# A change to a kernel

A Trainium2 kernel in raw Bass. Each change is traced through the code before it is run; then its result is given, and at the end why.

## The inputs

From the reference program:

~~~python
D_MODEL = 1024
BATCH = 1
SEQ = 256
DEPTH = 2
N_A = DEPTH // 2
N_B = DEPTH - N_A
N_DENSE = (DEPTH + 1) // 2
N_MOE = DEPTH // 2
HEAD_DIM = 128
N_HEADS_A = D_MODEL // HEAD_DIM
N_KV_HEADS_A = 2
GROUP_A = N_HEADS_A // N_KV_HEADS_A
N_IDX_HEADS = 8
IDX_DIM = 64
MAX_TOPK = 256
N_HEADS_B = D_MODEL // HEAD_DIM
ROPE_THETA = 500000.0
ROT_FRAC = 4
Q_BLOCK = 128
NORM_EPS = 1e-6
D_FF = 2816
N_EXPERTS = 8
TOP_K_EXPERTS = 2
A_Q = N_HEADS_A * HEAD_DIM
A_K = N_KV_HEADS_A * HEAD_DIM
A_V = N_KV_HEADS_A * HEAD_DIM
A_QI = N_IDX_HEADS * IDX_DIM
A_KI = IDX_DIM
A_WI = N_IDX_HEADS
A_IN = A_Q + A_K + A_V + A_QI + A_KI + A_WI
A_SPLITS = (A_Q, A_Q + A_K, A_Q + A_K + A_V, A_Q + A_K + A_V + A_QI, A_Q + A_K + A_V + A_QI + A_KI)
KV_B = 2 * N_HEADS_B * HEAD_DIM
kernel_name = "yoco_dsa_stickbreaking_moe_block"
_drawn_inputs = setup_inputs
def setup_inputs(seed: int = 0) -> dict:
    key = jax.random.key(seed)
    ks = iter(jax.random.split(key, 32))
    def w(shape, fan_in):
        return jax.random.normal(next(ks), shape, jnp.float32) * (fan_in ** -0.5)
    def gain(shape):
        return 1.0 + 0.02 * jax.random.normal(next(ks), shape, jnp.float32)
    return {
        "x": jax.random.normal(next(ks), (BATCH, SEQ, D_MODEL), jnp.float32),
        "a_norm_w": gain((N_A, D_MODEL)),
        "a_w_in": w((N_A, D_MODEL, A_IN), D_MODEL),
        "a_q_norm_w": gain((N_A, HEAD_DIM)),
        "a_k_norm_w": gain((N_A, HEAD_DIM)),
        "a_w_out": w((N_A, A_Q, D_MODEL), A_Q),
        "kv_norm_w": gain((D_MODEL,)),
        "kv_w": w((D_MODEL, KV_B), D_MODEL),
        "b_norm_w": gain((N_B, D_MODEL)),
        "b_w_q": w((N_B, D_MODEL, N_HEADS_B * HEAD_DIM), D_MODEL),
        "b_w_out": w((N_B, N_HEADS_B * HEAD_DIM, D_MODEL), N_HEADS_B * HEAD_DIM),
        "ffn_norm_w": gain((DEPTH, D_MODEL)),
        "dense_w_gate_up": w((N_DENSE, D_MODEL, 2 * D_FF), D_MODEL),
        "dense_w_down": w((N_DENSE, D_FF, D_MODEL), D_FF),
        "moe_router_w": w((N_MOE, D_MODEL, N_EXPERTS), D_MODEL),
        "moe_w_gate_up": w((N_MOE, N_EXPERTS, D_MODEL, 2 * D_FF), D_MODEL),
        "moe_w_down": w((N_MOE, N_EXPERTS, D_FF, D_MODEL), D_FF),
    }
def setup_inputs(seed=0):
    import zlib
    import numpy as np
    out = dict(_drawn_inputs(seed))
    spreads = {}
    factors = {'a_q_norm_w': 3.475, 'a_k_norm_w': 3.697, 'kv_norm_w': 2.736, 'b_norm_w': 3.362}
    for name, (base, spread) in spreads.items():
        noise = np.random.default_rng([zlib.crc32(name.encode()), seed]).standard_normal(out[name].shape)
        drawn = base * np.exp(spread * noise) if base else spread * noise
        out[name] = __import__('jax').numpy.asarray(drawn.astype(out[name].dtype))
    for name, factor in factors.items():
        out[name] = (out[name] * factor).astype(out[name].dtype)
    return out
~~~

## The kernel

This version passes the check below. Parts that the changes do not touch are left out, as marked.

~~~python
import concourse.bass as bass
from concourse import mybir
from concourse.alu_op_type import AluOpType as ALU
from contextlib import ExitStack
P = 128
TOK = 256
NT = TOK // P
DM = 1024
KD = DM // P
HD = 128
NH = 8
NKV = 2
# ... lines 13 to 19 left out
STEPS = F // FSTEP
NEXP = 8
SLOTS = 96
CHUNKS = -(-TOK // SLOTS)
JOBS = NEXP * CHUNKS
# ... lines 25 to 30 left out
NO_SLOT = -1.0e4
K_ID, K_BEFORE, K_AFTER, K_ONES, K_IMASK, K_SLOT, K_COS, K_SIN = 0, 128, 256, 384, 512, 768, 864, 896
K_EPS, K_ROW, K_TOKEN = 928, 929, 945
K_END = 947
NORM_A, NORM_F0, NORM_F1, NORM_KV, NORM_B = range(5)
T_IN, T_OUT, T_DENSE = 0, 5, 7
T_BQ, T_BK, T_BV, T_BO = T_DENSE + STEPS, T_DENSE + STEPS + 2, T_DENSE + STEPS + 4, T_DENSE + STEPS + 6
# ... lines 38 to 40 left out
def program(nc, x, a_norm_w, a_w_in, a_q_norm_w, a_k_norm_w, a_w_out, kv_norm_w, kv_w, b_norm_w,
# ... lines 42 to 45 left out
    AX = mybir.AxisListType
    ctx = ExitStack()
    with ctx:
        def sb(name, shape, dt=f32):
            return ctx.enter_context(nc.sbuf_tensor(name, shape, dt))
        def sem(name):
            return ctx.enter_context(nc.semaphore(name))
# ... lines 53 to 59 left out
        h = sb("h", [P, NT, DM])
        u = sb("u", [P, NT, DM])
        uT_hi = sb("uT_hi", [P, KD, TOK], f32r)
        uT_lo = sb("uT_lo", [P, KD, TOK], f32r)
# ... lines 64 to 71 stand in the diff
        nw = sb("nw", [P, 5 * KD])
        qk_w = sb("qk_w", [P, 2, HD])
        router = sb("router", [P, KD, NEXP])
        mean_sq = sb("mean_sq", [P, 4, NT, 2])
        rs = sb("rs", [P, 4, NT])
        one_out = sb("one_out", [1, 1])
# ... lines 78 to 81 left out
        rt = sb("rt", [P, 10, NT, NEXP])
        slot_of = sb("slot_of", [P, NT, JOBS + 1])
        gate_of = sb("gate_of", [P, NT, JOBS + 1])
        n_last_job = sb("n_last_job", [P, 1], i32)
# ... lines 86 to 91 left out
        ident, before, after = cst[:, K_ID:K_ID + P], cst[:, K_BEFORE:K_BEFORE + P], cst[:, K_AFTER:K_AFTER + P]
        ones, imask = cst[:, K_ONES:K_ONES + P], cst[:, K_IMASK:K_IMASK + 2 * P]
        eps = cst[:, K_EPS:K_EPS + 1]
        slot_no = cst[:, K_SLOT:K_SLOT + SLOTS]
# ... lines 96 to 119 left out
        bias = [take(128), take(256)]
# ... lines 121 to 132 left out
        d_raw = work[:, 1024:2048].rearrange("p (b f c) -> p b f c", b=2, f=2)
        d_hi = hid_hi[:, :].rearrange("p (f c) -> p f c", f=2)
        d_lo = hid_lo[:, :].rearrange("p (f c) -> p f c", f=2)
        m_hid = work[0:SLOTS, 0:1024].rearrange("p (b c) -> p b c", b=2)
# ... lines 137 to 143 stand in the diff
        m_u_lo = uT_lo[:, :, :].rearrange("p k t -> p (k t)")[:, 0:KD * SLOTS]
        m_hT_hi = hid_hi[:, 0:4 * SLOTS].rearrange("p (f c) -> p f c", f=4)
        m_hT_lo = hid_lo[:, 0:4 * SLOTS].rearrange("p (f c) -> p f c", f=4)
        y_first = u
        m_x = u[0:SLOTS, 0, :]
        y_second = up_ring[:, (T_MOE + 7) % RING, 0:NT * DM].rearrange("p (t c) -> p t c", t=NT)
        pair = [ctx.enter_context(nc.psum_tensor(f"pair{i}", [P, 1024], f32)) for i in range(4)]
        tile_bank = (0, 1, 7)
        bank = [pair[i // 2][:, 512 * (i % 2):512 * (i % 2) + 512] for i in range(8)]
        consts_in, x_in, rows_in, qkw_in, router_in = (sem(n) for n in
            ("consts_in", "x_in", "rows_in", "qkw_in", "router_in"))
        first_in = sem("first_in")
        up_in = [sem(f"up_in{s}") for s in range(RING)]
# ... lines 157 to 163 stand in the diff
        uT_ps, uT_h, uT_l = sem("uT_ps"), sem("uT_h"), sem("uT_l")
        proj_ps, proj_sb = sem("proj_ps"), sem("proj_sb")
# ... lines 166 to 172 left out
        res_ps = sem("res_ps")
        dve_chain = sem("dve_chain")
        silu_done, hid_raw, hid_h, hid_l = sem("silu_done"), sem("hid_raw"), sem("hid_h"), sem("hid_l")
        bk_sb, bq_sb = sem("bk_sb"), sem("bq_sb")
# ... lines 177 to 185 stand in the diff
        e_gather, e_u, e_u_h, e_u_l = sem("e_gather"), sem("e_u"), sem("e_u_h"), sem("e_u_l")
        e_scatter, e_added, out_done = sem("e_scatter"), sem("e_added"), sem("out_done")
# ... lines 188 to 192 left out
        u_ready, u_out, m_x_in, e_token_ps, e_token = (sem(n) for n in ("u_ready", "u_out", "m_x_in", "e_token_ps", "e_token"))
# ... lines 194 to 330 left out
        def _(pe):
            def uT_blocks(n):
                src = h if n in (0, 3) else u
                for t in range(NT):
                    if n == 0:
                        pe.wait_ge(x_in, 16 * NT)
                    elif n == 3:
                        pe.wait_ge(h_done, 11 + t)
                    else:
                        pe.wait_ge(u_done, NT * (n - 1) + t + 1)
                    for k in range(KD):
                        c = 256 * (k % 2) + P * t
                        mm = pe.transpose(bank[4 + k // 2][:, c:c + P], src[:, t, P * k:P * k + P], ident)
                        if t == NT - 1 and k % 2 == 1:
                            mm.then_inc(uT_ps, 1)
            def product(ps, a_hi, a_lo, b_hi, b_lo, start, stop, shared=False):
                pe.matmul(ps, a_hi, b_hi, start=start, stop=False, skip_group_check=shared)
                pe.matmul(ps, a_hi, b_lo, start=False, stop=False, skip_group_check=shared)
                return pe.matmul(ps, a_lo, b_hi, start=False, stop=stop, skip_group_check=shared)
            def token_columns(n, t, ps, cols=512):
                hi, lo = (buffer(b, n, 4 * cols).rearrange("p (k c) -> p k c", k=4) for b in (up_hi, up_lo))
                for j in range(4):
                    k = 4 * (n % 2) + j
# ... lines 354 to 362 stand in the diff
                        if t == 0 and n % 2 == 1:
                            mm.then_inc(res_ps, 1)
                    mm.then_inc(up_used, 1)
            pe.wait_ge(consts_in, 16)
            pe.wait_ge(rows_in, 16 * 4)
            pe.transpose(bank[0][:, 0:5 * KD], norm_rows[:, :], ident[0:5 * KD, 0:5 * KD]).then_inc(nw_ps, 1)
            uT_blocks(0)
            def project(j, halves=(0, 1)):
                cols = IN_COLS[j][1]
                for n in (2 * j + half for half in halves):
                    pe.wait_ge(up_l, n + 1)
                    if n < 2:
                        pe.wait_ge(uT_l, 2 * n + 2)
# ... lines 376 to 384 left out
                    mm.then_inc(up_used, 1)
# ... lines 386 to 516 left out
            def values(m):
# ... lines 518 to 525 left out
                mm.then_inc(up_used, 1)
# ... lines 527 to 538 left out
            values(3)
            sticks_after(3)
# ... lines 541 to 574 stand in the diff
                mm.then_inc(e_gather, 1)
            def tile_free(k, i):
# ... lines 577 to 582 left out
                elif tile >= 3 and tile % 2 == 1:
                    pe.wait_ge(e_silu, k * GROUPS + (seen + tile // 2))
                elif tile >= 4:
# ... lines 586 to 592 stand in the diff
                hi, lo = (buffer(b, p, 2048).rearrange("p (k c) -> p k c", k=4) for b in (up_hi, up_lo))
                for j in range(4):
                    c = slice(SLOTS * (4 * p + j), SLOTS * (4 * p + j + 1))
                    mm = product(bank[tile_bank[i % STEPS % 3]][0:SLOTS, :], m_u_hi[:, c], m_u_lo[:, c],
                                 hi[:, j, :], lo[:, j, :], p == 0 and j == 0, p == 1 and j == 3)
                mm.then_inc(up_used, 1)
# ... lines 599 to 606 left out
            def expert_dn(k, i):
                for f in range(2):
# ... lines 609 to 611 left out
                    if i % STEPS == 0 and f == 0:
                        pe.wait_ge(e_y_act, k + (i // STEPS + 1))
                        pe.wait_ge(e_y_dve, k + (i // STEPS + 1))
# ... lines 615 to 621 left out
            def iteration(k, i, last=False):
# ... lines 623 to 629 left out
                if i == 6 and last:
                    pe.wait_ge(e_pick, k + 1)
                    pe.wait_ge(e_u, k + 1)
# ... lines 633 to 637 left out
                if i == 5 and not last:
                    pe.wait_ge(e_u, k + 1)
                    slot_tokens(k + 1)
                if i >= DN_LATE and (i - DN_LATE < STEPS or not last):
                    expert_dn(k, i - DN_LATE)
# ... lines 643 to 650 stand in the diff
                job(k)
            pe.wait_ge(jobs_known, 1)
            last_job = pe.value_load(n_last_job[0:1, 0:1], min_val=NEXP - 1, max_val=JOBS - 1)
# ... lines 654 to 658 left out
            for half in range(2):
                pe.wait_ge((e_y_act, e_y_dve)[half], last_job + 2)
                c = slice(512 * half, 512 * half + 512)
                pe.matmul(pair[2][:, c], m_pickT[:, 0:P], m_y[:, c], start=True, stop=True).then_inc(e_scatter, 1)
            for half in range(2):
                c = slice(512 * half, 512 * half + 512)
                pe.matmul(pair[0][:, c], m_pickT[:, P:TOK], m_y[:, c], start=True, stop=True).then_inc(e_scatter, 1)
        @block.scalar
        def _(act):
            for r, w in ((NORM_A, a_norm_w), (NORM_F0, ffn_norm_w), (NORM_KV, kv_norm_w.unsqueeze(0))):
                n = KD * w.shape[0]
                act.dma_start(norm_rows[KD * r:KD * r + n, :], w.rearrange("l (k c) -> (l k) c", c=P)).then_inc(rows_in, 16)
            act.dma_start(qk_w[:, 0, :], a_q_norm_w[0].partition_broadcast(P)).then_inc(qkw_in, 16)
            act.dma_start(qk_w[:, 1, :], a_k_norm_w[0].partition_broadcast(P)).then_inc(qkw_in, 16)
            act.dma_start(router[:, :, :], moe_router_w[0].rearrange("(k p) e -> p k e", p=P)).then_inc(router_in, 16)
            def copy(out_, in_, scale=1.0):
                return act.activation(out_, in_, ACT.Copy, scale=scale)
            def up_piece(n):
# ... lines 677 to 680 left out
                if n >= 2:
                    act.wait_ge(up_used, n - 1)
                cols = piece_cols(n)
                copy(buffer(up_hi, n, 4 * cols), raw_piece(n, cols)).then_inc(up_h, 1)
            def dn_piece(n):
                if n % 2 == 0:
                    act.wait_ge(dn_in[(n // 2) % RING], dn_arrived(n // 2))
# ... lines 688 to 705 stand in the diff
                for t in range(NT):
                    act.wait_ge(ms_done, NT * n + t + 1)
                    act.activation(rs[:, n, t:t + 1], rs[:, n, t:t + 1], ACT.Sqrt).then_inc(root_done, 1)
            def uT_part(ready, norm):
                for b in range(4):
                    act.wait_ge(uT_ps, ready + b + 1)
                    for k in (2 * b, 2 * b + 1):
                        c = 256 * (k % 2)
                        e = copy(uT_hi[:, k, :], bank[4 + b][:, c:c + TOK], nw[:, KD * norm + k:KD * norm + k + 1])
                    e.then_inc(uT_h, 1)
            def output_part(n, ps):
                act.wait_ge(o_ps, n + 1)
                copy(uT_hi[:, 4 * (n % 2):4 * (n % 2) + 4, :], pair[ps][:, :].rearrange("p (i t) -> p i t", i=4)).then_inc(o_h, 1)
# ... lines 719 to 737 left out
            def qk_root_mean(g):
                act.wait_ge(proj_sb, (6, 8, 10)[g])
                for m, (t, i, v) in enumerate(heads(g)):
                    e = act.activation(sq[:, HD * m:HD * m + HD], v, ACT.Square, scale=HD ** -0.5,
                                       accum_out=qk_rs[:, g, t, i:i + 1])
# ... lines 743 to 770 left out
            for n in range(2):
                copy(qiT[:, 2 * n:2 * n + 2, :], bank[4 + n].rearrange("p (j t) -> p j t", j=2)).then_inc(idx_T_sb, 1)
            copy(kiT, bank[6][:, 0:TOK]).then_inc(idx_T_sb, 1)
# ... lines 774 to 781 left out
            qk_root_mean(1)
# ... lines 783 to 790 stand in the diff
                copy(dst, ps.rearrange("p (i t) -> p i t", i=2)).then_inc(qk_T_sb, 1)
# ... lines 792 to 800 left out
            for g in range(3):
                act.wait_ge(probT_ps, g + 1)
                if g == 0:
                    copy(probT[:, :, 0:P], pair[0][:, :].rearrange("p (i s) -> p i s", i=8)).then_inc(probT_sb, 1)
                else:
                    copy(probT[:, 4 * (g - 1):4 * g, P:], pair[g][:, :].rearrange("p (i s) -> p i s", i=4)).then_inc(probT_sb, 1)
# ... lines 807 to 814 left out
            for i in range(STEPS):
# ... lines 816 to 821 left out
                gate = pair[i % 2][:, :].rearrange("p (f c) -> p f c", f=2)[:, :, 0:TOK]
# ... lines 823 to 860 left out
            def values_copy(half):
                for t in range(NT):
                    if t == 0:
                        act.wait_ge(v_ps, half + 1)
                    else:
                        act.wait_ge(up_used, 2 * (T_BV + half + 1))
                    copy(v_b[:, t, 512 * half:512 * half + 512], bank[6 + t]).then_inc(v_sb, 1)
# ... lines 868 to 883 left out
            up_piece(2 * T_BO + 2)
            up_piece(2 * T_BO + 3)
            def up_half(k, i, p):
                if p == 0:
# ... lines 888 to 902 stand in the diff
                act.wait_ge(up_used, job_piece(T_MOE, 0, 0, k))
                copy(m_u_hi, m_u).then_inc(e_u_h, 1)
            def dn_step(k, i):
                for p in range(2):
# ... lines 907 to 909 left out
                    copy(buffer(dn_hi, p, DM), ffn_dn((STEPS + i % STEPS) % RING)[:, p, :]).then_inc(dn_h, 1)
            def silu_step(k, g):
                act.wait_ge(up_used, job_piece(T_MOE, STEPS * (g // GROUPS) + 2 * (g % GROUPS), 2, k))
# ... lines 913 to 915 left out
            def hidden_step(k, g):
                act.wait_ge(e_hT, k * GROUPS + (g + 1))
                n = hidden_blocks(g)
                copy(m_hT_hi[:, 0:n, :], bank[6][:, 0:n * SLOTS].rearrange("p (f c) -> p f c", f=n)).then_inc(e_hT_h, 1)
            def result(k):
                act.wait_ge(dn_used, job_piece(STEPS, STEPS, 0, k))
                act.wait_ge(y_saved, k + 1)
                copy(m_y[:, 0:512], bank[2][0:SLOTS, :]).then_inc(e_y_act, 1)
            def iteration(k, i, last=False):
# ... lines 925 to 939 left out
                if i == 7 and last:
                    act.wait_ge(e_pickT, 1)
                    copy(m_pickT, bank[5][0:SLOTS, 0:TOK]).then_inc(e_pickT_sb, 1)
            def job(k, last=False):
# ... lines 944 to 950 stand in the diff
                job(k)
            act.wait_ge(jobs_known, 1)
            last_job = act.value_load(n_last_job[0:1, 0:1], min_val=NEXP - 1, max_val=JOBS - 1)
# ... lines 954 to 958 left out
        def _(pool):
# ... lines 960 to 971 left out
            pool.memset(m_y, 0.0).then_inc(y_zero, 1)
            pool.wait_ge(y_zero, 1)
            pool.dma_start(y_rows[(NEXP - 1) * SLOTS:, :].rearrange("(j s) c -> s j c", s=SLOTS),
                           m_y.unsqueeze(1).to_broadcast([SLOTS, JOBS - NEXP + 1, DM])).then_inc(y_cleared, 16)
# ... lines 976 to 993 left out
            for t in range(NT):
                pool.wait_ge(u_ready, t + 1)
                pool.dma_start(u_rows[P * t:P * t + P, :], u[:, t, :]).then_inc(u_out, 16)
# ... lines 997 to 1004 stand in the diff
            then_next(pool.tensor_tensor(row, rank, expert_row, ALU.add))
            for c in range(1, CHUNKS):
                then_next(pool.tensor_scalar(spare, rank, SLOTS * c - NO_SLOT, float((NEXP - 1) * SLOTS), ALU.is_ge, ALU.mult))
                then_next(pool.tensor_tensor(row, row, spare, ALU.add))
# ... lines 1009 to 1022 left out
            then_next(pool.tensor_tensor(second_row, second_row, first_row, ALU.add))
            then_next(pool.tensor_scalar(rows_i[:, 0, :].unsqueeze(2), first_row, NO_SLOT, None, ALU.add))
            then_next(pool.tensor_scalar(rows_i[:, 1, :].unsqueeze(2), second_row, NO_SLOT, None, ALU.add))
# ... lines 1026 to 1032 stand in the diff
                pool.wait_ge(e_y_dve, k + 2)
                pool.dma_start(y_rows[bass.ds(k * SLOTS, SLOTS), :], m_y).then_inc(y_out, 16)
# ... lines 1035 to 1044 left out
            pool.wait_ge(e_gather, last_job + 1)
# ... lines 1046 to 1056 left out
        def _(dve):
            marks = [0]
            def mark(ins):
                marks[0] += 1
                ins.then_inc(dve_chain, 1)
                return marks[0]
            def reads(n):
                dve.wait_ge(dve_chain, n)
            def rstd(n, t):
                dve.wait_ge(sumsq, 4 * n + NT + t + 1)
                dve.scalar_tensor_tensor(rs[:, n, t:t + 1], mean_sq[:, n, t, 0:1], EPS, mean_sq[:, n, t, 1:2], ALU.add, ALU.add)\
                   .then_inc(ms_done, 1)
                dve.wait_ge(root_done, NT * n + t + 1)
                return dve.reciprocal(rs[:, n, t:t + 1], rs[:, n, t:t + 1])
            def normalise(n):
                for t in range(NT):
                    reads(mark(rstd(n, t)))
                    dve.tensor_scalar(u[:, t, :], h[:, t, :], rs[:, n, t:t + 1], None, ALU.mult).then_inc(u_done, 1)
            def up_piece(n):
                cols = piece_cols(n)
                dve.wait_ge(up_h, n + 1)
                dve.tensor_tensor(buffer(up_lo, n, 4 * cols), raw_piece(n, cols), buffer(up_hi, n, 4 * cols).bitcast(f32),
                                  ALU.subtract).then_inc(up_l, 1)
            def dn_piece(n):
                dve.wait_ge(dn_h, n + 1)
                dve.tensor_tensor(buffer(dn_lo, n, DM), ffn_dn((n // 2) % RING)[:, n % 2, :],
                                  buffer(dn_hi, n, DM).bitcast(f32), ALU.subtract).then_inc(dn_l, 1)
            def uT_part(m, norm):
                for b in range(4):
                    dve.wait_ge(uT_h, 4 * m + b + 1)
                    for k in (2 * b, 2 * b + 1):
                        c = 256 * (k % 2)
                        last = dve.scalar_tensor_tensor(uT_lo[:, k, :], bank[4 + b][:, c:c + TOK],
                                                        nw[:, KD * norm + k:KD * norm + k + 1],
                                                        uT_hi[:, k, :].bitcast(f32), ALU.mult, ALU.subtract)
                    last.then_inc(uT_l, 1)
            def output_part(n, ps):
                dve.wait_ge(o_h, n + 1)
# ... lines 1095 to 1109 stand in the diff
                c = cos[:, :, 0:16:step].unsqueeze(2).to_broadcast(shape)
                s = sin[:, :, 0:16:step].unsqueeze(2).to_broadcast(shape)
                tmp = rope_tmp
                t1, t2, t3, t4 = (tmp[:, 256 * j:256 * j + NT * n * half].rearrange("p (t n f) -> p t n f", t=NT, n=n)
# ... lines 1114 to 1122 left out
            dve.tensor_copy(nw[:, :], bank[0][:, 0:5 * KD]).then_inc(nw_done, 1)
# ... lines 1124 to 1127 left out
            for t in range(NT):
                rstd(0, t).then_inc(rs_done, 1)
# ... lines 1130 to 1186 left out
            for t in range(NT):
                reads(done[t])
                own = bias[t][:, P * t:P * t + P]
                done[t] = mark(dve.tensor_tensor(own, own, imask[:, P:2 * P], ALU.add))
            qk_rotate(1)
            qk_reciprocal(2)
# ... lines 1193 to 1201 stand in the diff
                prob, r, n, t = group(g)
                dve.wait_ge(logits_ps, g + 1)
                reads(done[t])
# ... lines 1205 to 1210 left out
                dve.tensor_reduce(soft[:, 0, r:r + n], prob, AX.X, ALU.max, negate=True).then_inc(rowmax_done, 1)
# ... lines 1212 to 1222 left out
            dve.wait_ge(h_done, 4)
# ... lines 1224 to 1263 left out
            def log_keep(j):
# ... lines 1265 to 1271 left out
                dve.scalar_tensor_tensor(lk[b], z, -SCALE, lb[b], ALU.mult, ALU.add).then_inc(keep_raw, 1)
            def exponent(j):
                dve.wait_ge(after_ps, j + 1)
                dve.tensor_tensor(neg[j % 2], both_banks(pair[2]), lb[j % 2], ALU.add).then_inc(expo_done, 1)
# ... lines 1276 to 1285 left out
            up_piece(n + 12)
            output_part(2, 0)
# ... lines 1288 to 1321 stand in the diff
            for t in range(NT):
                dve.tensor_tensor_scan(rank[:, t, :], ones[:, 0:NEXP], eq[:, t, :], 0.0, ALU.mult, ALU.add)
            reads(mark(dve.tensor_scalar(misc[:, :, 1:2], misc[:, :, 0:1], -1.0, 2.0, ALU.mult, ALU.add)))
# ... lines 1325 to 1338 stand in the diff
                for t in range(NT):
# ... lines 1340 to 1360 stand in the diff
                    .to_broadcast([P, 2, 4, SLOTS])
                src = pair[2][:, :].rearrange("p (b c) -> p b c", b=2)[:, :, 0:4 * SLOTS].rearrange("p b (j c) -> p b j c", j=4)
                dve.tensor_tensor(m_u.rearrange("p (b j c) -> p b j c", b=2, j=4), src, w, ALU.mult).then_inc(e_u, 1)
            def gathered_lo(k):
                dve.wait_ge(e_u, k + 1)
                dve.wait_ge(e_u_h, k + 1)
                dve.tensor_tensor(m_u_lo, m_u, m_u_hi.bitcast(f32), ALU.subtract).then_inc(e_u_l, 1)
            def add_saved(rows_in, rows, which, t):
                dve.wait_ge(rows_in[t], 16)
                dve.scalar_tensor_tensor(h[:, t, :], rows[:, t, :], rows_f[:, which, t, 0:1], h[:, t, :], ALU.mult, ALU.add)
            def add_scattered(k, t):
                for half in range(2):
                    c = slice(512 * half, 512 * half + 512)
                    dve.wait_ge(e_scatter, 2 * t + half + 1)
                    dve.scalar_tensor_tensor(h[:, t, c], (pair[2], pair[0])[t][:, c], gate_of[:, t, bass.ds(k + 1, 1)], h[:, t, c],
                                             ALU.mult, ALU.add).then_inc(e_added, 1)
            def dn_step(k, i):
                for p in range(2):
                    dve.wait_ge(dn_h, job_piece(STEPS, i, p + 1, k))
                    dve.tensor_tensor(buffer(dn_lo, p, DM), ffn_dn((STEPS + i % STEPS) % RING)[:, p, :],
                                      buffer(dn_hi, p, DM).bitcast(f32), ALU.subtract).then_inc(dn_l, 1)
            def multiply_step(k, g):
# ... lines 1383 to 1385 left out
                if cols == 512:
                    dve.wait_ge(up_used, job_piece(T_MOE, tile + 1, 2, k))
# ... lines 1388 to 1392 left out
            def hidden_lo(k, g):
                dve.wait_ge(e_hT_h, k * GROUPS + (g + 1))
                n = hidden_blocks(g)
                dve.tensor_tensor(m_hT_lo[:, 0:n, :], bank[6][:, 0:n * SLOTS].rearrange("p (f c) -> p f c", f=n),
                                  m_hT_hi[:, 0:n, :].bitcast(f32), ALU.subtract).then_inc(e_hT_l, 1)
            def result(k):
                dve.wait_ge(dn_used, job_piece(STEPS, STEPS, 0, k))
                dve.wait_ge(y_saved, k + 1)
                dve.tensor_copy(m_y[:, 512:1024], bank[3][0:SLOTS, :]).then_inc(e_y_dve, 1)
            def iteration(k, i, last=False):
# ... lines 1403 to 1414 left out
                if i >= DN_LATE and (i - DN_LATE < STEPS or not last):
                    dn_step(k, i - DN_LATE)
# ... lines 1417 to 1423 stand in the diff
                if i == 9 and not last:
                    gathered(k + 1)
                if last and i in (7, 8):
                    add_saved(y_in_first, y_first, 4, i - 7)
                if last and i in (10, 11):
                    add_saved(y_in_second, y_second, 5, i - 10)
# ... lines 1430 to 1444 stand in the diff
                    job(k)
            job(last_job, last=True)
# ... lines 1447 to 1481 left out
~~~

## The check

Each version is built for the chip and then run in the instruction-level simulator with its race detector on. The run must end, and the outputs must be finite and agree with the reference within bounds. A version can fail by a data race, a semaphore race, a deadlock, NaN or inf, wrong values, a read of memory that it has not written, or a refusal by the build. The simulator fills memory that was never written with NaN and refuses most reads of bytes that still belong to an earlier tile. The race detector takes semaphore waits and drains, with what follows from them, as order. Queue order serves between TensorE's matmuls and transposes, except in the row-tile case below; on another engine it does not order a compute instruction's write after an earlier compute instruction's read, whatever the distance. It also counts as data races, when nothing orders them, two engines on one PSUM bank and 32-partition quadrant, reads included; two matmuls from different row tiles of one tiling mode into one bank and quadrant; and two Pool instructions in which different Q7 cores both read or both write the same 16 partitions, the cores being counted from each operand's start partition. A wait on an engine's compute instruction covers its earlier compute instructions. Most reads of SBUF or PSUM bytes last written under another tensor's name are refused, padding included.

## Change 1, to the kernel above

~~~diff
--- before.py
+++ after.py
@@ -64,8 +64,6 @@
         q_T = sb("q_T", [P, NH, TOK])
         hid_hi = sb("hid_hi", [P, 512], f32r)
         hid_lo = sb("hid_lo", [P, 512], f32r)
-        router_hi = sb("router_hi", [P, KD * NEXP], f32r)
-        router_lo = sb("router_lo", [P, KD * NEXP], f32r)
         work = sb("work", [P, 6 * 384])
         kT_a = sb("kT_a", [P, NKV, TOK])
         norm_rows = sb("norm_rows", [5 * KD, P])
@@ -137,7 +135,7 @@
         m_pick = work[:, 1536:1536 + NT * SLOTS].rearrange("p (t c) -> p t c", t=NT)
         m_pickT = work[0:SLOTS, 1792:1792 + TOK]
         q_flat = q_T[:, :, :].rearrange("p h t -> p (h t)")
-        route_T = work[0:NEXP, 0:TOK]
+        h_T = q_T
         m_y = q_flat[0:SLOTS, 0:DM]
         m_u = q_flat[:, DM:DM + KD * SLOTS]
         m_u_hi = uT_hi[:, :, :].rearrange("p k t -> p (k t)")[:, 0:KD * SLOTS]
@@ -157,7 +155,7 @@
         dn_in = [sem(f"dn_in{s}") for s in range(RING)]
         up_h, up_l, up_used = sem("up_h"), sem("up_l"), sem("up_used")
         dn_h, dn_l, dn_used = sem("dn_h"), sem("dn_l"), sem("dn_used")
-        router_h, router_l = sem("router_h"), sem("router_l")
+        router_l = sem("router_l")
         nw_ps, nw_done = sem("nw_ps"), sem("nw_done")
         h_done = sem("h_done")
         sumsq, ms_done, root_done, rs_done, u_done = (sem(n) for n in ("sumsq", "ms_done", "root_done", "rs_done", "u_done"))
@@ -177,9 +175,10 @@
         z_ps, z_log, keep_raw, keep_done = sem("z_ps"), sem("z_log"), sem("keep_raw"), sem("keep_done")
         after_ps, expo_done, stick_raw, stick_done = sem("after_ps"), sem("expo_done"), sem("stick_raw"), sem("stick_done")
         v_ps, v_sb = sem("v_ps"), sem("v_sb")
-        routeT_ps, routeT_sb = sem("routeT_ps"), sem("routeT_sb")
+        hT_ps, hT_act, hT_dve = sem("hT_ps"), sem("hT_act"), sem("hT_dve")
         route_ps, route_top, route_exp, sel_done = sem("route_ps"), sem("route_top"), sem("route_exp"), sem("sel_done")
         rank_ps, jobs_known = sem("rank_ps"), sem("jobs_known")
+        first_gather, first_u_h, first_u_l = sem("first_gather"), sem("first_u_h"), sem("first_u_l")
         e_silu, e_raw, e_hT, e_hT_h, e_hT_l = sem("e_silu"), sem("e_raw"), sem("e_hT"), sem("e_hT_h"), sem("e_hT_l")
         e_y_act, e_y_dve = sem("e_y_act"), sem("e_y_dve")
         e_pick, e_pickT, e_pickT_sb = sem("e_pick"), sem("e_pickT"), sem("e_pickT_sb")
@@ -354,9 +353,11 @@
                     mm = product(ps[:, 0:cols], uT_hi[:, k, P * t:P * t + P], uT_lo[:, k, P * t:P * t + P],
                                  hi[:, j, :], lo[:, j, :], k == 0, k == KD - 1)
                 return mm
-            def residual_product(n0, first_bank):
+            def residual_product(n0, first_bank, before_last=None):
                 for n in range(2 * n0, 2 * n0 + 4):
                     half = n // 2 - n0
+                    if n == 2 * n0 + 3 and before_last is not None:
+                        before_last()
                     pe.wait_ge(up_l, n + 1)
                     for t in range(NT):
                         mm = token_columns(n, t, bank[first_bank + 2 * t + half])
@@ -541,34 +542,53 @@
             pe.wait_ge(v_sb, 4)
             weighted_values(att, lambda t, i: v_b[:, t, HD * i:HD * i + HD], (0, 1), stick_done)
             pe.wait_ge(o_l, 4)
-            residual_product(T_BO, 0)
-            uT_blocks(3)
-            pe.wait_ge(uT_l, 20)
+            def stream_T(half, t):
+                pe.wait_ge(h_done, 8 + 2 * half + t + 1)
+                for j in range(4):
+                    c = 512 * half + P * j
+                    mm = pe.transpose(bank[4 + 2 * half + t][:, P * j:P * j + P], h[:, t, c:c + P], ident)
+                mm.then_inc(hT_ps, 1)
+            def router_product(half, t):
+                pe.wait_ge((hT_act, hT_dve)[t], half + 1)
+                for k in range(4 * half, 4 * half + 4):
+                    mm = pe.matmul(bank[2 * t][:, 0:NEXP], h_T[:, k, P * t:P * t + P], router[:, k, :],
+                                   start=(k == 0), stop=(k == KD - 1))
+                return mm
+            def first_half_T():
+                stream_T(0, 0)
+                stream_T(0, 1)
+            residual_product(T_BO, 0, first_half_T)
             pe.wait_ge(router_l, 1)
-            for k in range(KD):
-                c = slice(NEXP * k, NEXP * k + NEXP)
-                mm = product(bank[0][0:NEXP, 0:TOK], router_hi[:, c], router_lo[:, c], uT_hi[:, k, :], uT_lo[:, k, :],
-                             k == 0, k == KD - 1)
-            mm.then_inc(routeT_ps, 1)
-            pe.wait_ge(routeT_sb, 1)
-            for t in range(NT):
-                mm = pe.transpose(bank[1][:, NEXP * t:NEXP * t + NEXP], route_T[:, P * t:P * t + P], ident[0:NEXP, 0:NEXP])
-            mm.then_inc(route_ps, 1)
+            stream_T(1, 0)
+            router_product(0, 0)
+            router_product(0, 1)
+            stream_T(1, 1)
+            router_product(1, 0).then_inc(route_ps, 1)
+            router_product(1, 1).then_inc(route_ps, 1)
             pe.wait_ge(sel_done, 1)
             routed = rt[:, 5]
-            pe.matmul(bank[0][:, 0:8], before, routed[:, 0, :], start=True, stop=True)
-            pe.matmul(bank[0][:, 8:16], ones, routed[:, 0, :], start=True, stop=False)
-            pe.matmul(bank[0][:, 8:16], before, routed[:, 1, :], start=False, stop=True)
-            pe.matmul(bank[0][:, 16:24], ones, routed[:, 0, :], start=True, stop=False)
-            pe.matmul(bank[0][:, 16:24], ones, routed[:, 1, :], start=False, stop=True).then_inc(rank_ps, 1)
+            pe.matmul(bank[6][:, 0:8], before, routed[:, 0, :], start=True, stop=True)
+            pe.matmul(bank[6][:, 8:16], ones, routed[:, 0, :], start=True, stop=False)
+            pe.matmul(bank[6][:, 8:16], before, routed[:, 1, :], start=False, stop=True)
+            pe.matmul(bank[6][:, 16:24], ones, routed[:, 0, :], start=True, stop=False)
+            pe.matmul(bank[6][:, 16:24], ones, routed[:, 1, :], start=False, stop=True).then_inc(rank_ps, 1)
             def slot_tokens(j):
                 pe.wait_ge(e_pick, j + 1)
                 for t in range(NT):
                     mm = pe.matmul(bank[4][0:SLOTS, 0:1], m_pick[:, t, :], cst[:, K_TOKEN + t:K_TOKEN + t + 1],
                                    start=(t == 0), stop=(t == NT - 1))
                 mm.then_inc(e_token_ps, 1)
+            def gather_first():
+                pe.wait_ge(e_pick, 1)
+                for k in range(KD):
+                    c = SLOTS * (k % 4)
+                    for t in range(NT):
+                        mm = pe.matmul(bank[4 + k // 4][:, c:c + SLOTS], h[:, t, P * k:P * k + P], m_pick[:, t, :],
+                                       start=(t == 0), stop=(t == NT - 1))
+                    if k % 2 == 1:
+                        mm.then_inc(first_gather if k < KD - 1 else e_gather, 1)
             def gather(j):
-                pe.wait_ge(m_x_in, 16 * j + 16)
+                pe.wait_ge(m_x_in, 16 * j)
                 for b in range(KD):
                     c = SLOTS * (b % 4)
                     mm = pe.transpose(bank[4 + b // 4][:, c:c + SLOTS], m_x[:, P * b:P * b + P], ident[0:SLOTS, 0:SLOTS])
@@ -586,7 +606,9 @@
                     pe.wait_ge(e_raw, k * GROUPS + (seen + tile // 2 - 1))
             def expert_up(k, i, p):
                 pe.wait_ge(up_l, job_piece(T_MOE, i, p + 1, k))
-                if i % STEPS == 0 and p == 0:
+                if i == 0:
+                    pe.wait_ge((first_u_l, e_u_l)[p], 1)
+                elif i % STEPS == 0 and p == 0:
                     pe.wait_ge(e_u_l, k + (i // STEPS + 1))
                 if i >= 3 and p == 0:
                     tile_free(k, i)
@@ -643,8 +665,7 @@
             def job(k, last=False):
                 for i in range(FIRST, STEPS + FIRST):
                     iteration(k, i, last)
-            slot_tokens(0)
-            gather(0)
+            gather_first()
             for i in range(FIRST):
                 iteration(0, i)
             with pe.Fori(0, NEXP - 1) as k:
@@ -688,18 +709,20 @@
                 if n >= 2:
                     act.wait_ge(dn_used, n - 1)
                 copy(buffer(dn_hi, n, DM), ffn_dn((n // 2) % RING)[:, n % 2, :]).then_inc(dn_h, 1)
+            def squares_half(n, half):
+                for t in range(NT):
+                    if n == 0:
+                        act.wait_ge(x_in, 16 * NT)
+                    else:
+                        act.wait_ge(h_done, 4 * (n - 1) + NT * half + t + 1)
+                    c = slice(512 * half, 512 * half + 512)
+                    act.activation(u[:, t, c], h[:, t, c], ACT.Square, scale=DM ** -0.5,
+                                   accum_out=mean_sq[:, n, t, half:half + 1]).then_inc(sumsq, 1)
             def squares(n):
                 if n > 0:
                     act.activation(one_out[:, :], ones[0:1, 0:1], ACT.Sqrt)
                 for half in range(2):
-                    for t in range(NT):
-                        if n == 0:
-                            act.wait_ge(x_in, 16 * NT)
-                        else:
-                            act.wait_ge(h_done, 4 * (n - 1) + NT * half + t + 1)
-                        c = slice(512 * half, 512 * half + 512)
-                        act.activation(u[:, t, c], h[:, t, c], ACT.Square, scale=DM ** -0.5,
-                                       accum_out=mean_sq[:, n, t, half:half + 1]).then_inc(sumsq, 1)
+                    squares_half(n, half)
                 if n > 0:
                     roots(n)
             def roots(n):
@@ -783,8 +806,6 @@
             qk_scale(1)
             proj_copy(4)
             qk_root_mean(2)
-            act.wait_ge(router_in, 16)
-            copy(router_hi[:, :], router[:, :, :].rearrange("p k e -> p (k e)")).then_inc(router_h, 1)
             for n, ps in enumerate((bank[4], bank[5], bank[6], bank[7], bank[0])):
                 act.wait_ge(qk_T, n + 1)
                 dst = kT_a[:, :, :] if n == 0 else q_T[:, 2 * (n - 1):2 * n, :]
@@ -888,15 +909,28 @@
                     act.wait_ge(up_in[(T_MOE + i % STEPS) % RING], job_up_arrived(i % STEPS, k + i // STEPS))
                 act.wait_ge(up_used, job_piece(T_MOE, i, p - 1, k))
                 copy(buffer(up_hi, p, 2048), raw_piece(2 * (T_MOE + i % STEPS) + p)).then_inc(up_h, 1)
-            uT_part(12, NORM_F1)
-            squares(3)
-            act.wait_ge(routeT_ps, 1)
-            copy(route_T, bank[0][0:NEXP, 0:TOK]).then_inc(routeT_sb, 1)
+            def stream_T(half):
+                act.wait_ge(hT_ps, 2 * half + 1)
+                copy(h_T[:, 4 * half:4 * half + 4, 0:P], bank[4 + 2 * half].rearrange("p (j c) -> p j c", j=4)).then_inc(hT_act, 1)
             up_half(0, 0, 0)
+            act.activation(one_out[:, :], ones[0:1, 0:1], ACT.Sqrt)
+            stream_T(0)
+            squares_half(3, 0)
+            stream_T(1)
             up_half(0, 0, 1)
+            squares_half(3, 1)
+            roots(3)
+            for k in range(KD):
+                if k % 2 == 0:
+                    act.wait_ge(*((first_gather, k // 2 + 1) if k < KD - 2 else (e_gather, 1)))
+                c = slice(SLOTS * k, SLOTS * k + SLOTS)
+                e = copy(m_u_hi[:, c], bank[4 + k // 4][:, SLOTS * (k % 4):SLOTS * (k % 4) + SLOTS],
+                         nw[:, KD * NORM_F1 + k:KD * NORM_F1 + k + 1])
+                if k % 2 == 1:
+                    e.then_inc(first_u_h, 1)
             act.wait_ge(route_top, 1)
             for t in range(NT):
-                e = act.activation(rt[:, 6, t, :], rt[:, 0, t, :], ACT.Exp, bias=rt[:, 9, t, 2:3])
+                e = act.activation(rt[:, 6, t, :], rt[:, 0, t, :], ACT.Exp, bias=rt[:, 9, t, 2:3], scale=rs[:, 3, t:t + 1])
             e.then_inc(route_exp, 1)
             def gathered(k):
                 act.wait_ge(e_u, k + 1)
@@ -944,7 +978,6 @@
                 act.activation(one_out[:, :], ones[0:1, 0:1], ACT.Silu)
                 for i in range(FIRST, STEPS + FIRST):
                     iteration(k, i, last)
-            gathered(0)
             for i in range(1, FIRST):
                 iteration(0, i)
             with act.Fori(0, NEXP - 1) as k:
@@ -997,8 +1030,6 @@
             def fetch(j):
                 pool.indirect_dma_start(m_x, None, u_rows, bass.IndirectOffsetOnAxis(slot_token[:, 0:1], 0)).then_inc(m_x_in, 16)
             pool.wait_ge(u_out, 16 * NT)
-            pool.wait_ge(e_token, 1)
-            fetch(0)
             pool.wait_ge(jobs_known, 1)
             rank, routed, gate, misc = rt[:, 3], rt[:, 5], rt[:, 7], rt[:, 9]
             row, second, first_row, second_row, gate1, gate2, kept, spare = (rows_f[:, j] for j in range(8))
@@ -1026,7 +1057,7 @@
             def save(k):
                 pool.wait_ge(y_saved, k + 1)
                 pool.wait_ge(e_gather, k + 1)
-                pool.wait_ge(e_token, k + 2)
+                pool.wait_ge(e_token, k + 1)
                 pool.tensor_tensor(tick, tick, tick, ALU.mult).then_inc(tick_done, 1)
                 fetch(k + 1)
                 pool.wait_ge(e_y_act, k + 2)
@@ -1095,15 +1126,17 @@
                 c = slice(4 * (n % 2), 4 * (n % 2) + 4)
                 dve.tensor_tensor(uT_lo[:, c, :], pair[ps][:, :].rearrange("p (i t) -> p i t", i=4),
                                   uT_hi[:, c, :].bitcast(f32), ALU.subtract).then_inc(o_l, 1)
+            def add_half(first_bank, tile0, res0, half):
+                for t in range(NT):
+                    if t == 0:
+                        dve.wait_ge(res_ps, res0 + half + 1)
+                    else:
+                        dve.wait_ge(up_used, 2 * (tile0 + half + 1))
+                    c = slice(512 * half, 512 * half + 512)
+                    dve.tensor_tensor(h[:, t, c], h[:, t, c], bank[first_bank + 2 * t + half], ALU.add).then_inc(h_done, 1)
             def add_residual(first_bank, tile0, res0):
                 for half in range(2):
-                    for t in range(NT):
-                        if t == 0:
-                            dve.wait_ge(res_ps, res0 + half + 1)
-                        else:
-                            dve.wait_ge(up_used, 2 * (tile0 + half + 1))
-                        c = slice(512 * half, 512 * half + 512)
-                        dve.tensor_tensor(h[:, t, c], h[:, t, c], bank[first_bank + 2 * t + half], ALU.add).then_inc(h_done, 1)
+                    add_half(first_bank, tile0, res0, half)
             def rope(v, half, step):
                 n = v.shape[2]
                 shape = [P, NT, n, half]
@@ -1193,9 +1226,10 @@
             qk_rotate(2)
             up_piece(10)
             up_piece(11)
-            dve.wait_ge(router_h, 1)
-            dve.tensor_tensor(router_lo[:, :], router[:, :, :].rearrange("p k e -> p (k e)"),
-                              router_hi[:, :].bitcast(f32), ALU.subtract).then_inc(router_l, 1)
+            dve.wait_ge(router_in, 16)
+            dve.tensor_tensor(router[:, :, :], router[:, :, :],
+                              nw[:, KD * NORM_F1:KD * NORM_F1 + KD].unsqueeze(2).to_broadcast([P, KD, NEXP]),
+                              ALU.mult).then_inc(router_l, 1)
             def group(g):
                 return (prob0, 0, 8, 0) if g == 0 else (prob1[:, 4 * (g - 1):4 * g, :], 4 + 4 * g, 4, 1)
             for g in range(3):
@@ -1288,34 +1322,33 @@
             output_part(3, 1)
             up_piece(n + 13)
             up_piece(2 * T_BO + 2)
+            add_half(0, T_BO, 2, 0)
             up_piece(2 * T_BO + 3)
-            add_residual(0, T_BO, 2)
             def up_half(k, i, p):
                 dve.wait_ge(up_h, job_piece(T_MOE, i, p + 1, k))
                 dve.tensor_tensor(buffer(up_lo, p, 2048), raw_piece(2 * (T_MOE + i % STEPS) + p),
                                   buffer(up_hi, p, 2048).bitcast(f32), ALU.subtract).then_inc(up_l, 1)
-            dve.memset(m_y[:, 0:512], 0.0).then_inc(e_y_act, 1)
-            dve.memset(m_y[:, 512:1024], 0.0).then_inc(e_y_dve, 1)
-            dve.memset(slot_of[:, :, JOBS:JOBS + 1], NO_SLOT)
-            dve.memset(gate_of[:, :, 0:1], 0.0)
-            uT_part(4, NORM_F1)
+            def stream_T(half):
+                dve.wait_ge(hT_ps, 2 * half + 2)
+                dve.tensor_copy(h_T[:, 4 * half:4 * half + 4, P:TOK], bank[5 + 2 * half].rearrange("p (j c) -> p j c", j=4))\
+                   .then_inc(hT_dve, 1)
+            dve.memset(slot_of[:, :, JOBS:JOBS + 1], NO_SLOT).then_inc(e_y_act, 1)
+            dve.memset(gate_of[:, :, 0:1], 0.0).then_inc(e_y_dve, 1)
+            stream_T(0)
+            up_half(0, 0, 0)
+            add_half(0, T_BO, 2, 1)
+            stream_T(1)
             lg, gt, eq, rank, fits, routed, ex, gate = (rt[:, j] for j in range(8))
             misc = rt[:, 9]
             wide = [P, NT, NEXP]
             for t in range(NT):
-                last = rstd(3, t)
-            reads(mark(last))
-            for t in range(NT):
-                dve.tensor_scalar(u[:, t, :], h[:, t, :], rs[:, 3, t:t + 1], None, ALU.mult).then_inc(u_ready, 1)
-            dve.wait_ge(route_ps, 1)
-            for t in range(NT):
-                last = dve.tensor_scalar(lg[:, t, :], bank[1][:, NEXP * t:NEXP * t + NEXP], rs[:, 3, t:t + 1], None, ALU.mult)
+                dve.wait_ge(route_ps, t + 1)
+                last = dve.tensor_copy(lg[:, t, :], bank[2 * t][:, 0:NEXP])
             reads(mark(last))
             for t in range(NT):
                 last = dve.max(top8[:, t, :], lg[:, t, :])
             reads(mark(last))
             first, second = top8[:, :, 0:1], top8[:, :, 1:2]
-            dve.tensor_scalar(misc[:, :, 2:3], first, -1.0, None, ALU.mult).then_inc(route_top, 1)
             dve.tensor_tensor(misc[:, :, 0:1], first, second, ALU.is_gt)
             dve.tensor_tensor(gt, lg, second.to_broadcast(wide), ALU.is_gt)
             reads(mark(dve.tensor_tensor(eq, lg, second.to_broadcast(wide), ALU.is_equal)))
@@ -1325,14 +1358,12 @@
             reads(mark(dve.tensor_tensor(fits, rank, misc[:, :, 1:2].to_broadcast(wide), ALU.is_le)))
             reads(mark(dve.tensor_tensor(fits, fits, eq, ALU.mult)))
             dve.tensor_tensor(routed, fits, gt, ALU.add).then_inc(sel_done, 1)
+            for t in range(NT):
+                last = rstd(3, t)
+            reads(mark(last))
             dve.wait_ge(sel_done, 1)
-            dve.wait_ge(route_exp, 1)
-            reads(mark(dve.tensor_tensor(ex, ex, routed, ALU.mult)))
-            reads(mark(dve.tensor_reduce(misc[:, :, 3:4], ex, AX.X, ALU.add)))
-            reads(mark(dve.reciprocal(misc[:, :, 4:5], misc[:, :, 3:4])))
-            reads(mark(dve.tensor_tensor(gate, ex, misc[:, :, 4:5].to_broadcast(wide), ALU.mult)))
             dve.wait_ge(rank_ps, 1)
-            ranks = bank[0][:, 0:NT * NEXP].rearrange("p (t e) -> p t e", t=NT)
+            ranks = bank[6][:, 0:NT * NEXP].rearrange("p (t e) -> p t e", t=NT)
             reads(mark(dve.tensor_scalar(rank, ranks, -NO_SLOT, None, ALU.add)))
             reads(mark(dve.tensor_tensor(rank, rank, routed, ALU.mult)))
             def pick(j):
@@ -1340,21 +1371,45 @@
                     last = dve.tensor_scalar(m_pick[:, t, :], slot_no, slot_of[:, t, bass.ds(j, 1)], None, ALU.is_equal)
                 last.then_inc(e_pick, 1)
             def tokens_known(j):
-                dve.wait_ge(e_token_ps, j + 1)
+                dve.wait_ge(e_token_ps, j)
                 dve.tensor_copy(slot_token[:, 0:1], bank[4][0:SLOTS, 0:1]).then_inc(e_token, 1)
             slots = [dve.tensor_scalar(slot_of[:, :, NEXP * c:NEXP * (c + 1)], rank, NO_SLOT - SLOTS * c, None, ALU.add)
                      for c in range(CHUNKS)]
             reads(mark(slots[-1]))
-            pick(0)
-            for c in range(CHUNKS):
-                dve.tensor_copy(gate_of[:, :, 1 + NEXP * c:1 + NEXP * (c + 1)], gate)
-            tokens_known(0)
-            reads(mark(dve.tensor_reduce(misc[:, 0, 5:6], bank[0][:, 2 * NEXP:3 * NEXP], AX.X, ALU.max)))
+            for t in range(NT):
+                last = dve.tensor_scalar(m_pick[:, t, :], slot_no, slot_of[:, t, 0:1], rs[:, 3, t:t + 1],
+                                         ALU.is_equal, ALU.mult)
+            last.then_inc(e_pick, 1)
+            for t in range(NT):
+                last = dve.tensor_scalar(misc[:, t, 2:3], first[:, t, :], rs[:, 3, t:t + 1], -1.0, ALU.mult, ALU.mult)
+            last.then_inc(route_top, 1)
+            for k in range(KD):
+                if k % 2 == 0:
+                    dve.wait_ge(first_u_h, k // 2 + 1)
+                c = slice(SLOTS * k, SLOTS * k + SLOTS)
+                last = dve.scalar_tensor_tensor(m_u_lo[:, c], bank[4 + k // 4][:, SLOTS * (k % 4):SLOTS * (k % 4) + SLOTS],
+                                                nw[:, KD * NORM_F1 + k:KD * NORM_F1 + k + 1], m_u_hi[:, c].bitcast(f32),
+                                                ALU.mult, ALU.subtract)
+                if k % 4 == 3:
+                    last.then_inc((first_u_l, e_u_l)[k // 4], 1)
+            up_half(0, 0, 1)
+            for t in range(NT):
+                dve.tensor_scalar(u[:, t, :], h[:, t, :], rs[:, 3, t:t + 1], None, ALU.mult).then_inc(u_ready, 1)
+            dve.wait_ge(e_u_l, 1)
+            reads(mark(dve.tensor_reduce(misc[:, 0, 5:6], bank[6][:, 2 * NEXP:3 * NEXP], AX.X, ALU.max)))
             reads(mark(dve.tensor_scalar(misc[:, 0, 6:7], misc[:, 0, 5:6], float(SLOTS), float(JOBS - NEXP),
                                          ALU.is_gt, ALU.mult)))
             for t in range(NT):
                 dve.tensor_tensor_scan(rows_f[:, 1, t, :], ones[:, 0:NEXP], routed[:, t, :], 0.0, ALU.mult, ALU.add)
-            dve.tensor_scalar(n_last_job[:, :], misc[:, 0, 6:7], float(NEXP - 1), None, ALU.add).then_inc(jobs_known, 1)
+            dve.tensor_scalar(n_last_job[:, :], misc[:, 0, 6:7], float(NEXP - 1), None, ALU.add).then_inc(e_u, 1)
+            dve.wait_ge(route_exp, 1)
+            reads(mark(dve.tensor_tensor(ex, ex, routed, ALU.mult)))
+            reads(mark(dve.tensor_reduce(misc[:, :, 3:4], ex, AX.X, ALU.add)))
+            reads(mark(dve.reciprocal(misc[:, :, 4:5], misc[:, :, 3:4])))
+            reads(mark(dve.tensor_tensor(gate, ex, misc[:, :, 4:5].to_broadcast(wide), ALU.mult)))
+            for c in range(CHUNKS):
+                last = dve.tensor_copy(gate_of[:, :, 1 + NEXP * c:1 + NEXP * (c + 1)], gate)
+            last.then_inc(jobs_known, 1)
             def gathered(k):
                 dve.wait_ge(e_gather, k + 1)
                 w = nw[:, KD * NORM_F1:KD * (NORM_F1 + 1)].rearrange("p (b j) -> p b j", b=2).unsqueeze(3)\
@@ -1417,7 +1472,7 @@
                 if g is not None and (g < GROUPS or not last):
                     hidden_lo(k, g)
                 if i == 4 and not last:
-                    dve.wait_ge(e_token_ps, k + 1)
+                    dve.wait_ge(e_gather, k + 1)
                     pick(k + 1)
                 if i == 6 and not last:
                     tokens_known(k + 1)
@@ -1430,15 +1485,11 @@
             def job(k, last=False):
                 for i in range(FIRST, STEPS + FIRST):
                     iteration(k, i, last)
-            dve.wait_ge(jobs_known, 1)
-            up_half(0, 0, 0)
-            up_half(0, 0, 1)
-            gathered(0)
-            gathered_lo(0)
             for i in range(1, FIRST):
                 iteration(0, i)
             with dve.Fori(0, NEXP - 1) as k:
                 job(k)
+            dve.wait_ge(jobs_known, 1)
             last_job = dve.value_load(n_last_job[0:1, 0:1], min_val=NEXP - 1, max_val=JOBS - 1)
             with dve.If(last_job > NEXP - 1):
                 with dve.Fori(NEXP - 1, JOBS - 1) as k:
~~~

### Trace

1. The diff, hunk by hunk.
   - SBUF: `router_hi` and `router_lo` are removed (64 columns each); `h_T = q_T` replaces `route_T`.
   - Semaphores: `router_h` and `routeT_*` go; `hT_ps`, `hT_act`, `hT_dve`, `first_gather`, `first_u_h`, `first_u_l` come.
   - TensorE: `residual_product` gets a callback. `stream_T` transposes `h` into banks 4 to 7. `router_product` uses banks 0 and 2. Ranks move to bank 6. `gather_first` fills banks 4 and 5. `gather` waits `16 * j`. `expert_up` waits on `first_u_l`/`e_u_l` at `i == 0`.
   - ScalarE: `squares_half`; the router copy is removed; `stream_T`; eight `m_u_hi` copies; `Exp` gains a scale; `gathered(0)` is removed.
   - Pool: `fetch(0)` is removed; `e_token` waits `k + 1`.
   - VectorE: `add_half`; `router` scaled in place; stand-in increments of `e_y_act`, `e_y_dve`, `e_u`; job 0's pick scaled by `rs`; `m_u_lo` in eight parts; token counts shifted; `gathered(0)` and `gathered_lo(0)` removed.

2. Residual and stream. `h_done` stands at 8 before block B's output, and `add_half` adds 9, 10 for half 0 and 11, 12 for half 1. `stream_T(half, t)` waits 8 + 2·half + t + 1, giving 9, 10, 11, 12, which matches. Can the callback block its own producer? It sits before piece `2*T_BO+3`; VectorE runs `add_half(0, T_BO, 2, 0)` before `up_piece(2 * T_BO + 3)`, and that add needs only pieces `2*T_BO` and `2*T_BO+1`, already issued. No cycle.

3. Banks of the stream. Half 0 writes banks 4 and 5 while residual pieces use banks 0 to 3. ScalarE reads bank 4 at `hT_ps` ≥ 1 and VectorE bank 5 at ≥ 2; half 1 gives bank 6 at ≥ 3 and bank 7 at ≥ 4. Each reader meets a bank whose four transposes are finished. `router_product(0, t)` starts in bank 0 or 2 after `hT_act` or `hT_dve`, which follow `h_done` 9 and 10, the adds that read those banks. `route_ps` reaches 1 when bank 0 is complete, so VectorE copies bank 0 while TensorE writes bank 2. This closes.

4. `h_T` operands. Both halves of the token axis are written (ScalarE 0:P, VectorE P:TOK) for k 0 to 3 and 4 to 7 before their matmuls. `router` is scaled once under `router_in` ≥ 16, and `router_l` is waited before the product. The old reads of `q_T` by TensorE precede its `hT_ps` increments. What orders Pool's earlier use of `m_y` against these writes is in lines left out.

5. Values. Logits now lack the factor `rs`. It is positive per token, so the ranking stands, and `Exp` uses `scale=rs` with bias `-first*rs`. The first pick carries `rs`, and the `m_u_hi` copy carries `nw`. The arithmetic agrees.

6. `gather_first`, by hand. Its writes and increments are:
   `mm = pe.matmul(bank[4 + k // 4][:, c:c + SLOTS], h[:, t, P * k:P * k + P], m_pick[:, t, :],`
   `if k % 2 == 1:` / `mm.then_inc(first_gather if k < KD - 1 else e_gather, 1)`.
   - k=0, 1: bank 4, columns 0:192, then `first_gather` 1.
   - k=2, 3: bank 4, columns 192:384, then `first_gather` 2.
   - k=4, 5: bank 5, columns 0:192, then `first_gather` 3.
   - k=6, 7: bank 5, columns 192:384, then `e_gather` 1.
   TensorE has one wait, `pe.wait_ge(e_pick, 1)`, before the loop and none inside it.

7. The reader. ScalarE at k=0 waits `first_gather` ≥ 1 and then reads `bank[4]` columns 0:96 and 96:192, all 128 partitions. Is that read ordered against the matmuls for k=2 and 3? They come after the increment it waited for, and TensorE waits for nothing from ScalarE before them. So TensorE writes bank 4 and ScalarE reads bank 4, all four quadrants, with no order between them. Disjoint columns do not help: the Trainium skill's page "PSUM — Partial Sum Buffer" says that two engines on one bank and quadrant collide even at different addresses, and the check counts that as a race. The same pair recurs in bank 5, with the read at `first_gather` ≥ 3 beside the writes for k=6 and 7.

8. Does some earlier wait on ScalarE close it? Before the loop stands `roots(3)`, which waits on `ms_done` from VectorE's `rstd`. That runs before the first pick is written, so it says nothing about matmuls issued after `e_pick`. The race stays.

9. VectorE makes a second pair. At k=0 it waits `first_u_h` ≥ 1, incremented after ScalarE's copy k=1, and reads `bank[4]`. ScalarE's copies for k=2 and 3 read `bank[4]` after that increment with no wait on VectorE. Reads against reads count too. The older `uT_part` does not have this shape: there each bank holds two blocks and the increment follows the bank's last one.

10. Shifted counts. `e_gather`, `e_pick`, `e_u`, `e_u_l`, `e_y_act` and `e_y_dve` each keep a first increment from a replacement. `m_x_in` has its wait in `gather` lowered by 16, one transfer; `e_token` in `save` and `e_token_ps` in `tokens_known` have theirs lowered by one. Is `e_u_h` treated likewise? ScalarE's `gathered(0)` gave its first increment; the replacement increments `first_u_h` instead. `gathered_lo(k)` still has `dve.wait_ge(e_u_h, k + 1)`.

11. For job 1 the printed producer, ScalarE's `gathered(1)`, brings `e_u_h` to 1, while `gathered_lo(1)` would wait for 2. The next increment, in `gathered(2)`, needs `e_u` ≥ 3 from a later VectorE `gathered(2)`. VectorE would stand there for ever. The loop call of `gathered_lo` is in a left-out line, but the argument `k + 1` is what matches its neighbour `gathered(k + 1)`. This hang lies inside job 0's steady iterations, well after the first gather.

12. Remaining places. `expert_up` at i=0 reads `m_u_hi` and `m_u_lo` columns for blocks 4p to 4p+3. `first_u_l` follows block 3 and `e_u_l` block 7, so this holds. Bank 6's ranks are read after `rank_ps`, whose increment is on the last of those matmuls, and `slot_tokens(1)` in bank 4 waits `e_u`, which VectorE raises after its own bank reads. Both close.

13. Two faults stand. The bank conflict in the first gather is printed in full, holds on every schedule because no wait exists in either direction, and is met before any job loop. The `e_u_h` shortfall would hang later. The forecast is a data race on PSUM bank 4, TensorE's writes for k=2 and 3 against ScalarE's read for k=0, with the ScalarE and VectorE reads behind it.

Verdict before the run: it fails with a data race (chance of passing: 3 in 100).

### Result

The version failed with a data race.

~~~text
PsumBankConflict: PSUM bank conflict (core 0): Activation READ(pair2) and the earlier PE WRITE(pair2) both use PSUM bank 4, partitions 0-31, and nothing orders them: the earlier instruction is PE instruction #2484 and engine Activation is only synchronized with PE instructions through #2480.
Prior Instruction I-3759 :  PE Matmult out=[dt.float32@pair2_set+288:[[1024, 128], [1, 96]]] in=[dt.float32@work_set+1632:[[2304, 128], [1, 96]], dt.float32@h_set+1408:[[2048, 128], [1, 128]]] start_tensor_calc=False stop_tensor_calc=True tile_size=(128, 128) tile_position=(0, 0)  update:S[first_gather]++1
Current Instruction I-6173 : ACT Activation wait:S[first_gather]>=1 out=[dt.float32r@uT_hi_set:[[2048, 128], [1, 96]]] in=[dt.float32@pair2_set:[[1024, 128], [1, 96]], 0, dt.float32@nw_set+16:[[40, 128], [1, 1]], 0] func=ActivationFunctionType.Copy 
~~~

## Trying a fix

Step 7 found this fault: PE #2484 is the k=2, t=0 matmul at bank 4 column 192, or a later one beside it, while the Activation wait `first_gather` ≥ 1 orders PE only through #2480, k=1. Steps 9 to 11 name the slips mended too.

~~~diff
--- before.py
+++ after.py
@@ -586,6 +586,6 @@
                         mm = pe.matmul(bank[4 + k // 4][:, c:c + SLOTS], h[:, t, P * k:P * k + P], m_pick[:, t, :],
                                        start=(t == 0), stop=(t == NT - 1))
-                    if k % 2 == 1:
-                        mm.then_inc(first_gather if k < KD - 1 else e_gather, 1)
+                    if k % 4 == 3:
+                        mm.then_inc((first_gather, e_gather)[k // 4], 1)
             def gather(j):
                 pe.wait_ge(m_x_in, 16 * j)
@@ -922,11 +922,11 @@
             roots(3)
             for k in range(KD):
-                if k % 2 == 0:
-                    act.wait_ge(*((first_gather, k // 2 + 1) if k < KD - 2 else (e_gather, 1)))
+                if k % 4 == 0:
+                    act.wait_ge((first_gather, e_gather)[k // 4], 1)
                 c = slice(SLOTS * k, SLOTS * k + SLOTS)
                 e = copy(m_u_hi[:, c], bank[4 + k // 4][:, SLOTS * (k % 4):SLOTS * (k % 4) + SLOTS],
                          nw[:, KD * NORM_F1 + k:KD * NORM_F1 + k + 1])
-                if k % 2 == 1:
-                    e.then_inc(first_u_h, 1)
+                if k % 4 == 3:
+                    e.then_inc((first_u_h, e_u_h)[k // 4], 1)
             act.wait_ge(route_top, 1)
             for t in range(NT):
@@ -1385,6 +1385,6 @@
             last.then_inc(route_top, 1)
             for k in range(KD):
-                if k % 2 == 0:
-                    dve.wait_ge(first_u_h, k // 2 + 1)
+                if k % 4 == 0:
+                    dve.wait_ge((first_u_h, e_u_h)[k // 4], 1)
                 c = slice(SLOTS * k, SLOTS * k + SLOTS)
                 last = dve.scalar_tensor_tensor(m_u_lo[:, c], bank[4 + k // 4][:, SLOTS * (k % 4):SLOTS * (k % 4) + SLOTS],
~~~

Each bank is now handed over whole: TensorE signals after k=3 and k=7, ScalarE after its fourth copy from the bank, and only then VectorE reads. `e_u_h` regains its first increment, so `gathered_lo(1)` finds 2 and left-out waits keep their counts. No cycle appears, since each engine waits only for the one before it. What weighs against a pass is a later fault hidden behind the first, in the shifted counts or the reused `q_T` bytes. Chance of passing: 75 in 100.

The patched version passed the check.

The pass bears out bank-wise handover; the `e_u_h` hunk was not tested alone, and the patched version was not run on a chip. It cures the fault. It gives up handing over pairs, so a bank's first two blocks wait for its last two. Pairs in banks of their own would keep that if such banks were free at this point. The message fixes #2484 exactly: `h_set+1408` is 1024 + 128·3, so it is k=3, t=1. The forecast's statement that left-out waits keep their counts rests on lines that are not printed.

## Why change 1 failed

The rule that decides the case is the check's: two engines on one PSUM bank and quadrant need an order between them, reads included, whichever columns they touch. Before the change the first gather went through `gather`, whose `mm.then_inc(e_gather, 1)` came once, after all blocks.

For `e_u_h` the rule is that a replaced first pass must still supply every increment that later waits of the form `k + 1` count on, or those waits must be lowered.

A chip would be exposed too: the Trainium skill's PSUM page says such overlapping accesses raise `PSUM_COLLISION` and mostly give the reader wrong data, without arbitration.

The trace in hindsight. The forecast was right, by the reported cause. Steps 6 and 7 decided it, and they hold. Step 9's ScalarE and VectorE read pair is real in the printed lines but was never reported by a run; the patched version orders it as well. The `e_u_h` shortfall of steps 10 and 11 was not run either; the call site of `gathered_lo` is left out, so the hang is likely. The patched version gives `e_u_h` its first increment again, which fits the unchanged `k + 1`. Step 4's question about Pool's earlier use of `m_y` rested on left-out lines; the later pass leaves no report there in the simulator.

To carry over. When a PSUM result is handed over in parts, check in each bank and quadrant that the reader of one part is ordered against every access that another engine makes to the other parts; when a first pass is replaced, recount every semaphore it used to increment.
